# A change to a kernel

A Trainium2 kernel in raw Bass. Each change is traced through the code before it is run; then its result is given, and at the end why.

## The inputs

From the reference program:

~~~python
D_MODEL = 1024
BATCH = 1
SEQ = 128
DEPTH = 1
DEC_BATCH = 1
DEC_SEQ = 512
PAST_LEN = 256
GRID_W = 64
CONV_WIDTH = 512
CONV_K = 3
NA_HEADS = 8
NA_HEAD_DIM = 64
NA_WIDTH = NA_HEADS * NA_HEAD_DIM
WIN_H = 8
WIN_W = 16
COL_BLOCK = 16
COL_BAND = 32
PEER_HEADS = 8
PEER_KEY_DIM = 256
N_KEYS = 128
N_EXPERTS = N_KEYS * N_KEYS
PEER_TOPK = 16
PEER_BLOCK = 128
LN_EPS = 1e-5
NEG_INF = -1e30
ALPHA = (2 * DEPTH) ** 0.25
BETA = (8 * DEPTH) ** -0.25
IN_COLS = 3 * CONV_WIDTH + 3 * NA_WIDTH + 2 * D_MODEL
IN_SPLITS = (CONV_WIDTH, 2 * CONV_WIDTH, 3 * CONV_WIDTH,
             3 * CONV_WIDTH + NA_WIDTH, 3 * CONV_WIDTH + 2 * NA_WIDTH,
             3 * CONV_WIDTH + 3 * NA_WIDTH, 3 * CONV_WIDTH + 3 * NA_WIDTH + D_MODEL)
kernel_name = "hybrid_flow_shortconv_natten_peer_step"
_drawn_inputs = setup_inputs
def setup_inputs(seed: int = 0) -> dict:
    key = jax.random.key(seed)
    ks = jax.random.split(key, 24)
    def nrm(k, shape, s):
        return jax.random.normal(k, shape, jnp.float32) * s
    cache_shape = (DEC_BATCH, DEPTH, PAST_LEN, NA_HEADS, NA_HEAD_DIM)
    return {
        'x_prompt': nrm(ks[0], (BATCH, SEQ, D_MODEL), 1.0),
        'x_sample': nrm(ks[1], (DEC_BATCH, DEC_SEQ, D_MODEL), 1.0),
        'cache_k': nrm(ks[2], cache_shape, 1.0),
        'cache_v': nrm(ks[3], cache_shape, 1.0),
        'c': nrm(ks[4], (DEC_BATCH, D_MODEL), 1.0),
        'c_ctx': nrm(ks[5], (D_MODEL,), 1.0),
        'w_ada': nrm(ks[6], (DEPTH, D_MODEL, 6 * D_MODEL), 0.5 * D_MODEL ** -0.5),
        'b_ada': nrm(ks[7], (DEPTH, 6 * D_MODEL), 0.02),
        'w_in': nrm(ks[8], (DEPTH, D_MODEL, IN_COLS), D_MODEL ** -0.5),
        'conv_w': nrm(ks[9], (DEPTH, CONV_K, CONV_WIDTH), CONV_K ** -0.5),
        'w_conv_out': nrm(ks[10], (DEPTH, CONV_WIDTH, D_MODEL), CONV_WIDTH ** -0.5),
        'w_na_out': nrm(ks[11], (DEPTH, NA_WIDTH, D_MODEL), NA_WIDTH ** -0.5),
        'rpb': nrm(ks[12], (DEPTH, NA_HEADS, 2 * WIN_H - 1, 2 * WIN_W - 1), 0.1),
        'w_o': nrm(ks[13], (DEPTH, D_MODEL, D_MODEL), BETA * D_MODEL ** -0.5),
        'ln1_g': 1.0 + nrm(ks[14], (DEPTH, D_MODEL), 0.02),
        'ln1_b': nrm(ks[15], (DEPTH, D_MODEL), 0.02),
        'w_query': nrm(ks[16], (DEPTH, D_MODEL, PEER_HEADS * PEER_KEY_DIM), D_MODEL ** -0.5),
        'sub_keys': nrm(ks[17], (DEPTH, PEER_HEADS, 2, N_KEYS, PEER_KEY_DIM // 2), (PEER_KEY_DIM // 2) ** -0.5),
        'expert_u': nrm(ks[18], (DEPTH, N_EXPERTS, D_MODEL), D_MODEL ** -0.5),
        'expert_v': nrm(ks[19], (DEPTH, N_EXPERTS, D_MODEL), BETA),
        'ln2_g': 1.0 + nrm(ks[20], (DEPTH, D_MODEL), 0.02),
        'ln2_b': nrm(ks[21], (DEPTH, D_MODEL), 0.02),
    }
def setup_inputs(seed=0):
    import zlib
    import numpy as np
    out = dict(_drawn_inputs(seed))
    spreads = {}
    factors = {'cache_k': 7.762, 'cache_v': 6.773, 'rpb': 64.0, 'ln2_g': 8.702, 'ln2_b': 8.108}
    for name, (base, spread) in spreads.items():
        noise = np.random.default_rng([zlib.crc32(name.encode()), seed]).standard_normal(out[name].shape)
        drawn = base * np.exp(spread * noise) if base else spread * noise
        out[name] = __import__('jax').numpy.asarray(drawn.astype(out[name].dtype))
    for name, factor in factors.items():
        out[name] = (out[name] * factor).astype(out[name].dtype)
    return out
~~~

## The kernel

This version passes the check below. Parts that the changes do not touch are left out, as marked.

~~~python
from contextlib import ExitStack
import numpy as np
import concourse.bass as bass
from concourse import mybir
ALU = mybir.AluOpType
ACT = mybir.ActivationFunctionType
AX = mybir.AxisListType.X
F32 = mybir.dt.float32
U32 = mybir.dt.uint32
P = 128
D = 1024
KD = D // P
CTX, LAT = 128, 512
NT = CTX + LAT
TILES = NT // P
SECTIONS = ((0, CTX), (CTX, LAT))
GRID_W, ROWS = 64, 8
PAST = 256
HEADS, HD = 8, 64
WIN_W, COL_BLOCK, COL_BAND = 16, 16, 32
WIDE = COL_BLOCK + COL_BAND
BLOCKS = GRID_W // COL_BLOCK
RPB_H, RPB_W = 15, 31
PEER_HEADS, TOPK, NKEYS = 8, 16, 128
HK = PEER_HEADS * TOPK
CAND = TOPK * TOPK
GROUP = 8
GROUPS = HK // GROUP
SCALE = HD ** -0.5
ALPHA = 2.0 ** 0.25
EPS = 1e-5
NEG = -1e30
LOWEST = -3.0e38
HALF = 512
WSLOTS = 3
BAND_START = [min(max(j * COL_BLOCK - WIN_W // 2, 0), GRID_W - COL_BAND) for j in range(BLOCKS)]
MASK_OF = [0, 1, 1, 2]
def window_mask():
    m = np.zeros((P, 3, COL_BAND), np.float32)
    for j in (0, 1, 3):
        for p in range(P):
            q = j * COL_BLOCK + p % COL_BLOCK
            start = min(max(q - WIN_W // 2, 0), GRID_W - WIN_W)
            cols = BAND_START[j] + np.arange(COL_BAND)
            m[p, MASK_OF[j], (cols < start) | (cols >= start + WIN_W)] = NEG
    return m.reshape(P, 3 * COL_BAND)
def weight_loads():
    loads = [("ada", g) for g in range(4)]
    for n, g in enumerate(PROJ):
        loads.append(("in", g))
        if n < 4:
            loads += [("ada", 4 + 2 * n), ("ada", 5 + 2 * n)]
    loads.append(("in", 5))
    for s in range(2):
        for hf in range(2):
            loads += [("gconv", s, hf), ("gna", s, hf), ("branch", s, hf)]
        loads += [("out", s, 0), ("out", s, 1)]
        loads += [("query", s, g) for g in range(4)]
    return loads
PROJ = (0, 2, 1, 3, 4)
def mod_adds(g):
    return g + 1 if g < 4 else g + 2
# ... lines 63 to 66 left out
UNITS = units()
NU = len(UNITS)
def exps_upto(n):
    return 4 * (n + 1) if n < 2 else 8 + (n - 1)
def outputs_upto(n):
    return n + 1 if n < 2 else 2 + (n - 1) // 2
def out_block(n):
    return n if n < 2 else 2 + (n - 2) // 2
def backbone(nc, x_prompt, x_sample, xT, ck_T, cache_v, c_T, w_ada, b_ada, w_in, convw_T, w_conv_out,
             w_na_out, rpb_rows, w_o, ln1_g, ln1_b, w_query, sub_keys_T, expert_u, expert_v, ln2_g, ln2_b,
             ident_in, mask_in, iota_in, y_prompt, y_sample, new_k, new_v):
    mods_d = nc.dram_tensor("mods_d", (2, 6 * D), F32, kind="Internal").ap()
    x1_d = nc.dram_tensor("x1_d", (NT, D), F32, kind="Internal").ap()
    u2_d = nc.dram_tensor("u2_d", (NT, D), F32, kind="Internal").ap()
    def rows(prompt, sample, e):
        return prompt[0] if e == 0 else sample[0, (e - 1) * P:e * P, :]
    with ExitStack() as ctx:
        def sem(name):
            return ctx.enter_context(nc.semaphore(name))
        arena = ctx.enter_context(nc.sbuf_tensor("arena", [P, 52736], F32))
        psum = ctx.enter_context(nc.psum_tensor("psum", [P, 8 * HALF], F32))
        def bank(b, n=1):
            return psum[:, b * HALF:(b + n) * HALF]
        def at(off, *shape):
            n = int(np.prod(shape))
            v = arena[:, off:off + n]
            if len(shape) == 2:
                v = v.rearrange("p (a b) -> p a b", b=shape[1])
            if len(shape) == 3:
                v = v.rearrange("p (a b c) -> p a b c", b=shape[1], c=shape[2])
            return v
        W = [at(4096 * i, KD, HALF) for i in range(WSLOTS)]
        UT = at(12288, KD, NT)
        Aq, Bk, Cy = at(17408, 4, NT), at(19968, 4, NT), at(22528, 4, NT)
        MT = at(17408, KD, LAT)
        V = at(25088, TILES, HALF)
        VB = at(27648, 2 * BLOCKS, HALF)
        MODS = at(27648, 6 * D)[0:2, :]
        SG = [at(27648 + 1024 * i, 2, HALF) for i in range(2)]
        XB = [at(29696 + 1024 * i, D) for i in range(2)]
        CK = at(31744, 4, PAST)
        CV = at(32768, 2, HALF)
        XR = [at(31744 + 1024 * i, D) for i in range(2)]
        WB = at(33792, HEADS, ROWS, WIDE)
        U2 = [at(33792 + 1024 * i, D) for i in range(2)]
        YNA = at(36864, 4, NT)
        CT = at(36864, 4, NT)
        S = [at(39424 + HALF * i, HALF) for i in range(3)]
        PT = [at(40960 + HALF * i, HALF) for i in range(2)]
        PRM = [at(o, D) for o in (25088, 26112, 39424, 40448, 35840)]
        SK = at(41984, 2 * PEER_HEADS, NKEYS)
        QT = at(44032, 4, LAT)
        CANDS = at(27648, PEER_HEADS, CAND)
        EQ = at(29696, PEER_HEADS, CAND)
        IDN = at(46080, P)
        ZERO = at(46208, HALF)
        VAL = at(46720, TILES, 2 * PEER_HEADS * TOPK)
        IDX = at(48000, 2 * PEER_HEADS * TOPK).bitcast(U32)
        IDXF = at(48256, 2 * PEER_HEADS * TOPK)
        EID = at(48512, TILES, HK).bitcast(U32)
        GATE = at(49152, TILES, HK)
        MODT = at(49792, 16, 2)
        CONVW = at(49824, 4, 3)
        MASK = at(49836, 3, COL_BAND)
        IOTA = at(49932, TOPK)
        CT2 = at(49948, KD, 2)
        SIL = at(49964, KD, 2)
        NMAX = at(49980, 3, 4)
        RSUM = at(49992, 3, 4)
        RINV = at(50004, 3, 4)
        STAT = at(50016, 12)
        MV = at(50028, 2)
        RSTD = at(50030, 2)
        SMAX = at(50032, HK)
        AF = at(50160, HK)
        BF = at(50288, HK)
        POS = at(50416, HK).bitcast(U32)
        TOPS = at(50544, PEER_HEADS, TOPK)
        GSUM = at(50672, PEER_HEADS)
        DOT = at(50680, GROUP)
        GEL = at(50688, GROUP)
        WGT = at(50696, GROUP)
        RING = at(50704, GROUP).bitcast(U32)
        PA = at(50712, HK).bitcast(U32)
        PB = at(50840, HK).bitcast(U32)
        SW = at(50968, 4, NKEYS)
        KTOK = at(51480, HALF)
        I0 = at(51992, HK)
        I1 = at(52120, HK)
        UR = [at(1024 * i, D) for i in range(GROUP)]
        VR = [at(8192 + 1024 * i, D) for i in range(GROUP)]
        DG = [at(16384 + P * i, P) for i in range(GROUP)]
        U2B = [at(17408 + 1024 * i, D) for i in range(2)]
        X1B = [at(19456 + 1024 * i, D) for i in range(2)]
        PRM2 = [at(21504 + 1024 * i, D) for i in range(3)]
        YR = [at(25088 + 1024 * i, D) for i in range(2)]
# ... lines 163 to 181 left out
        q_done, q_out, ss_done, topk_step, pick_step, gexp_done = (
            sem("q_done"), sem("q_out"), sem("ss_done"), sem("topk_step"), sem("pick_step"), sem("gexp_done"))
        tile_in = [sem("tile_in0"), sem("tile_in1")]
        prm2_in, u_land, v_land = sem("prm2_in"), [sem(f"u_land{i}") for i in range(GROUP)], [
            sem(f"v_land{i}") for i in range(GROUP)]
        ring_ready, u_free, v_free, gelu_done, w_ready, diag_ready = (
            sem("ring_ready"), sem("u_free"), sem("v_free"), sem("gelu_done"), sem("w_ready"), sem("diag_ready"))
        zero_set, y_done, fin_step, fsqrt_done = (
            sem("zero_set"), sem("y_done"), sem("fin_step"), sem("fsqrt_done"))
        y_out = [sem("y_out0"), sem("y_out1")]
        loads = weight_loads()
# ... lines 193 to 211 left out
        def w_cols(w, c0, n=HALF):
            return w[:, c0:c0 + n].rearrange("(k p) n -> p k n", p=P)
        def all_stored(eng):
            for i in range(2):
                eng.wait_ge(store_out[i], 32 * len(range(i, TILES, 2)))
        block = ctx.enter_context(nc.Block())
        @block.sync
        def _(sp):
            for n, key in enumerate(loads):
                if n >= WSLOTS:
                    sp.wait_ge(*freed_by(loads[n - WSLOTS]))
                dst, done = W[n % WSLOTS], w_land[n % WSLOTS]
                kind = key[0]
                if kind == "ada":
                    sp.dma_start(dst, w_cols(w_ada[0], key[1] * HALF)).then_inc(done, 16)
                elif kind == "in":
                    sp.dma_start(dst, w_cols(w_in[0], key[1] * HALF)).then_inc(done, 16)
                elif kind == "gconv":
                    sp.dma_start(dst, w_cols(w_in[0], (6 + key[2]) * HALF)).then_inc(done, 16)
                elif kind == "gna":
                    sp.dma_start(dst, w_cols(w_in[0], (8 + key[2]) * HALF)).then_inc(done, 16)
                elif kind == "branch":
                    sp.dma_start(dst[:, 0:4, :], w_cols(w_conv_out[0], key[2] * HALF)).then_inc(done, 16)
                    sp.dma_start(dst[:, 4:8, :], w_cols(w_na_out[0], key[2] * HALF)).then_inc(done, 16)
                elif kind == "out":
                    sp.dma_start(dst, w_cols(w_o[0], key[2] * HALF)).then_inc(done, 16)
                else:
                    sp.dma_start(dst, w_cols(w_query[0], key[2] * HALF)).then_inc(done, 16)
            sp.wait_ge(pick_step, PICKS * TILES)
            sp.dma_start(PRM2[1], ln2_g[0:1, :].partition_broadcast(P)).then_inc(prm2_in, 16)
            sp.dma_start(PRM2[2], ln2_b[0:1, :].partition_broadcast(P)).then_inc(prm2_in, 16)
            sp.dma_start(PRM2[0], mods_d[0:1, 5 * D:6 * D].partition_broadcast(P)).then_inc(prm2_in, 16)
            all_stored(sp)
            for e in range(TILES):
                if e >= 2:
                    sp.wait_ge(fin_step, FIN * (e - 1))
                sp.dma_start(U2B[e % 2], u2_d[e * P:(e + 1) * P, :]).then_inc(tile_in[e % 2], 16)
                sp.dma_start(X1B[e % 2], x1_d[e * P:(e + 1) * P, :]).then_inc(tile_in[e % 2], 16)
                if e >= 1:
                    sp.wait_ge(fin_step, FIN * e)
                    sp.dma_start(rows(y_prompt, y_sample, e - 1), YR[(e - 1) % 2]).then_inc(y_out[(e - 1) % 2], 16)
                if e == 1:
                    sp.dma_start(PRM2[0], mods_d[1:2, 5 * D:6 * D].partition_broadcast(P)).then_inc(prm2_in, 16)
            sp.wait_ge(fin_step, FIN * TILES)
            sp.dma_start(rows(y_prompt, y_sample, TILES - 1), YR[(TILES - 1) % 2]).then_inc(y_out[(TILES - 1) % 2], 16)
            for i in range(2):
                sp.wait_ge(y_out[i], 16 * len(range(i, TILES, 2)))
            sp.wait_ge(cache_out, 32)
        def store_tile(pool, e):
            pool.wait_ge(ln_step, LNS * (e + 1))
            pool.dma_start(x1_d[e * P:(e + 1) * P, :], XR[e % 2]).then_inc(store_out[e % 2], 16)
            pool.dma_start(u2_d[e * P:(e + 1) * P, :], U2[e % 2]).then_inc(store_out[e % 2], 16)
        @block.gpsimd
        def _(pool):
# ... lines 266 to 318 left out
            pool.wait_ge(pick_step, PICKS * TILES)
            pool.wait_ge(q_out, 32)
            all_stored(pool)
            for e in range(TILES):
                with pool.Fori(0, GROUPS) as g:
                    for hb in range(2):
                        first = GROUP * GROUPS * e + GROUP * g + (GROUP // 2) * hb
                        pool.wait_ge(u_free, first + GROUP // 2)
                        pool.wait_ge(v_free, first + GROUP // 2)
                        own = slice((GROUP // 2) * hb, (GROUP // 2) * (hb + 1))
                        pool.tensor_copy(RING[:, own], EID[:, e, bass.ds(GROUP * g + (GROUP // 2) * hb, GROUP // 2)]
                                         ).then_inc(ring_ready, 1)
                        pool.wait_ge(ring_ready, 1)
                        pool.sem_clear(ring_ready)
                        for b in range(own.start, own.stop):
                            pool.indirect_dma_start(UR[b], None, expert_u[0], bass.IndirectOffsetOnAxis(
                                ap=RING[:, b:b + 1], axis=0)).then_inc(u_land[b], 16)
                        for b in range(own.start, own.stop):
                            pool.indirect_dma_start(VR[b], None, expert_v[0], bass.IndirectOffsetOnAxis(
                                ap=RING[:, b:b + 1], axis=0)).then_inc(v_land[b], 16)
        @block.tensor
        def _(pe):
            def ada(g):
                w = weights(pe, ("ada", g))
                if g >= 2:
                    pe.wait_ge(mod_added, mod_adds(g - 2))
                for k in range(KD):
                    mm = pe.matmul(bank(6 + g % 2)[0:2, :], SIL[:, k, :], w[:, k, :], start=k == 0, stop=k == KD - 1)
                mm.then_inc(ada_done, 1)
# ... lines 348 to 513 left out
            pe.wait_ge(zero_set, 1)
            for e in range(TILES):
# ... lines 516 to 520 left out
                if e == 0:
                    mm.then_inc(v_free, GROUP)
                with pe.Fori(0, GROUPS) as g:
                    for b in range(GROUP):
                        pe.wait_ge(v_land[b], 16 * GROUPS * e + 16 * g + 16)
                        pe.wait_ge(diag_ready, HK * e + GROUP * g + (b + 1))
                        for hf in range(2):
                            mm = pe.matmul(y[:, hf * HALF:(hf + 1) * HALF], DG[b], VR[b][:, hf * HALF:(hf + 1) * HALF],
                                           start=False, stop=False)
                        mm.then_inc(v_free, 1)
# ... lines 531 to 534 left out
        def _(act):
# ... lines 536 to 576 left out
            def take_turned(n):
                act.wait_ge(pt_done, n + 1)
                if n >= 2:
                    act.wait_ge(pv_done, n - 1)
                act.activation(PT[n % 2], bank(2 + n % 2), ACT.Copy).then_inc(pt_out, 1)
# ... lines 582 to 604 left out
            for s, (t0, n_tok) in enumerate(SECTIONS):
# ... lines 606 to 621 left out
                for f in range(16 * s, 16 * s + 16):
                    act.wait_ge(q_done, f + 1)
                    qg = f // 4
                    if qg >= 1:
                        act.wait_ge(ss_done, qg if s == 0 or qg == 4 else 4 + 4 * (qg - 4))
                    act.activation(QT[:, f % 4, 0:n_tok], bank(f % 2)[:, 0:n_tok], ACT.Copy).then_inc(q_out, 1)
                for e in tiles:
                    act.wait_ge(pick_step, PICKS * e + SUB_AT)
                    act.activation(SMAX, SMAX, ACT.Exp).then_inc(gexp_done, 1)
            for e in range(TILES):
                def groups(lo, hi):
                    with act.Fori(lo, hi) as g:
                        at_g = HK * e + GROUP * g
                        act.wait_ge(u_free, at_g + 2 * GROUP)
                        act.activation(GEL, DOT, ACT.Gelu).then_inc(gelu_done, 1)
                        act.wait_ge(w_ready, GROUPS * e + g + 1)
                        for b in range(GROUP):
                            act.wait_ge(v_free, at_g + (b + 1))
                            act.activation(DG[b], IDN, ACT.Copy, scale=WGT[:, b:b + 1]).then_inc(diag_ready, 1)
                groups(0, 2)
                if e >= 1:
                    act.wait_ge(fin_step, FIN * (e - 1) + 6)
                    act.activation(RSTD[:, 0:1], MV[:, 1:2], ACT.Sqrt).then_inc(fsqrt_done, 1)
                groups(2, GROUPS)
            act.wait_ge(fin_step, FIN * (TILES - 1) + 6)
            act.activation(RSTD[:, 0:1], MV[:, 1:2], ACT.Sqrt).then_inc(fsqrt_done, 1)
        @block.vector
        def _(dve):
            def layer_norm(step, base, out, gain, shift, sqrt_sem, sqrt_count):
                for hf in range(2):
                    dve.bn_stats(STAT[:, 6 * hf:6 * hf + 6], out[:, hf * HALF:(hf + 1) * HALF]).then_inc(step, 1)
                dve.wait_ge(step, base + 2)
                dve.bn_aggr(MV, STAT).then_inc(step, 1)
                dve.wait_ge(step, base + 3)
                dve.tensor_scalar(MV[:, 1:2], MV[:, 1:2], EPS, None, ALU.add).then_inc(step, 1)
                dve.wait_ge(sqrt_sem, sqrt_count)
                dve.reciprocal(RSTD[:, 1:2], RSTD[:, 0:1]).then_inc(step, 1)
                dve.wait_ge(step, base + 5)
                dve.tensor_scalar(out, out, MV[:, 0:1], RSTD[:, 1:2], ALU.subtract, ALU.mult).then_inc(step, 1)
                dve.wait_ge(step, base + 6)
                dve.tensor_tensor(out, out, gain, ALU.mult).then_inc(step, 1)
                dve.wait_ge(step, base + 7)
                dve.tensor_tensor(out, out, shift, ALU.add).then_inc(step, 1)
# ... lines 665 to 732 left out
            def normalise(n):
                parts = 4 if UNITS[n][0] == "ctx" else 1
                dve.wait_ge(exp_done, exps_upto(n))
                dve.reciprocal(RINV[:, n % 3, 0:parts], RSUM[:, n % 3, 0:parts]).then_inc(recip_done, 1)
                dve.wait_ge(recip_done, n + 1)
                for i in range(parts):
                    v = S[n % 3][:, i * (HALF // parts):(i + 1) * (HALF // parts)]
                    dve.tensor_scalar(v, v, RINV[:, n % 3, i:i + 1], None, ALU.mult).then_inc(norm_done, 1)
# ... lines 741 to 745 left out
            def route(e):
                base = PICKS * e
                val = VAL[:, e, :].rearrange("p (h s k) -> p h s k", s=2, k=TOPK)
                idxf = IDXF.rearrange("p (h s k) -> p h s k", s=2, k=TOPK)
                cube = [P, PEER_HEADS, TOPK, TOPK]
                dve.wait_ge(topk_step, 80 if e == 0 else 400)
                if e >= 1:
                    dve.wait_ge(pick_step, base)
                step = [base]
                def done(ins):
                    step[0] += 1
                    ins.then_inc(pick_step, 1)
                def settle():
                    dve.wait_ge(pick_step, step[0])
                cands = CANDS.rearrange("p h (a b) -> p h a b", b=TOPK)
                eq = EQ.rearrange("p h (a b) -> p h a b", b=TOPK)
                done(dve.tensor_tensor(cands, val[:, :, 0, :].unsqueeze(3).to_broadcast(cube),
                                       val[:, :, 1, :].unsqueeze(2).to_broadcast(cube), ALU.add))
                done(dve.tensor_copy(IDXF, IDXS[e]))
                settle()
                pos = POS.rearrange("p (h k) -> p h k", k=TOPK)
                for lo in (0, 8):
                    for h in range(PEER_HEADS):
                        done(dve.max(TOPS[:, h, lo:lo + 8], CANDS[:, h, :]))
                    settle()
                    for h in range(PEER_HEADS):
                        done(dve.max_index(pos[:, h, lo:lo + 8], TOPS[:, h, lo:lo + 8], CANDS[:, h, :]))
                    settle()
                    if lo == 0:
                        for h in range(PEER_HEADS):
                            done(dve.match_replace(CANDS[:, h, :], TOPS[:, h, 0:8], CANDS[:, h, :], LOWEST))
                        settle()
                smax = SMAX.rearrange("p (h k) -> p h k", k=TOPK)
                done(dve.tensor_tensor(smax, TOPS, TOPS[:, :, 0:1].to_broadcast([P, PEER_HEADS, TOPK]), ALU.subtract))
                assert step[0] == base + SUB_AT
                done(dve.tensor_scalar(PA, POS, 4, None, ALU.logical_shift_right))
                done(dve.tensor_scalar(PB, POS, TOPK - 1, None, ALU.bitwise_and))
                settle()
                done(dve.tensor_copy(AF, PA))
                done(dve.tensor_copy(BF, PB))
                settle()
                iota = IOTA.unsqueeze(1).unsqueeze(1).to_broadcast(cube)
                for side, digit, res in ((0, AF, I0), (1, BF, I1)):
                    d4 = digit.rearrange("p (h k) -> p h k", k=TOPK).unsqueeze(3).to_broadcast(cube)
                    done(dve.tensor_tensor(eq, d4, iota, ALU.is_equal))
                    settle()
                    done(dve.tensor_tensor(eq, eq, idxf[:, :, side, :].unsqueeze(2).to_broadcast(cube), ALU.mult))
                    settle()
                    done(dve.tensor_reduce(res.rearrange("p (h k) -> p h k", k=TOPK), eq, AX, ALU.add))
                    settle()
                done(dve.scalar_tensor_tensor(EID[:, e, :], I0, float(NKEYS), I1, ALU.mult, ALU.add))
                dve.wait_ge(gexp_done, e + 1)
                done(dve.tensor_reduce(GSUM, smax, AX, ALU.add))
                settle()
                done(dve.reciprocal(GSUM, GSUM))
                settle()
                done(dve.tensor_tensor(GATE[:, e, :].rearrange("p (h k) -> p h k", k=TOPK), smax,
                                       GSUM.unsqueeze(2).to_broadcast([P, PEER_HEADS, TOPK]), ALU.mult))
                assert step[0] == base + PICKS, step[0] - base
            IDXS = [IDX] + [at(33792 + 256 * i, 2 * PEER_HEADS * TOPK).bitcast(U32) for i in range(4)]
            for s, (t0, n_tok) in enumerate(SECTIONS):
# ... lines 807 to 833 left out
                for qg in range(4):
                    for tl, e in enumerate(tiles):
# ... lines 836 to 844 left out
                        def best(c, lo):
                            o = (4 * qg + c) * TOPK + lo
                            return slice(o, o + 8)
                        for lo in (0, 8):
# ... lines 849 to 855 left out
                            if lo == 0:
                                for c in range(4):
                                    dve.match_replace(SW[:, c, :], VAL[:, e, best(c, 0)], sc[:, c * P:(c + 1) * P], LOWEST
                                                      ).then_inc(topk_step, 1)
                                dve.wait_ge(topk_step, 20 * si + 12)
                for e in tiles:
                    route(e)
            def finish(e):
                base = FIN * e
                yr = YR[e % 2]
                dve.wait_ge(y_done, e + 1)
                dve.wait_ge(prm2_in, 48 if e == 0 else 64)
                if e >= 2:
                    dve.wait_ge(y_out[e % 2], 16 * (e // 2))
                dve.tensor_tensor(yr, bank(4 + 2 * (e % 2), 2), PRM2[0], ALU.mult).then_inc(fin_step, 1)
                dve.wait_ge(fin_step, base + 1)
                dve.scalar_tensor_tensor(yr, X1B[e % 2], ALPHA, yr, ALU.mult, ALU.add).then_inc(fin_step, 1)
                dve.wait_ge(fin_step, base + 2)
                layer_norm(fin_step, base + 2, yr, PRM2[1], PRM2[2], fsqrt_done, e + 1)
            dve.wait_ge(pick_step, PICKS * TILES)
            dve.memset(DOT, 0.0).then_inc(u_free, GROUP)
            dve.wait_ge(u_free, GROUP)
            for e in range(TILES):
                dve.wait_ge(tile_in[e % 2], 32 * (e // 2 + 1))
                def groups(lo, hi):
                    with dve.Fori(lo, hi) as g:
                        for b in range(GROUP):
                            dve.wait_ge(u_land[b], 16 * GROUPS * e + 16 * g + 16)
                            dve.tensor_tensor_reduce(UR[b], UR[b], U2B[e % 2], 1.0, 0.0, ALU.mult, ALU.add,
                                                     DOT[:, b:b + 1]).then_inc(u_free, 1)
                        dve.wait_ge(gelu_done, GROUPS * e + g + 1)
                        dve.tensor_tensor(WGT, GEL, GATE[:, e, bass.ds(GROUP * g, GROUP)], ALU.mult).then_inc(w_ready, 1)
                groups(0, 2)
                if e >= 1:
                    finish(e - 1)
                groups(2, GROUPS)
            finish(TILES - 1)
LNS = 12
FIN = 10
SUB_AT = 2 + 5 * PEER_HEADS + 1
PICKS = SUB_AT + 4 + 6 + 4
_OUTS = [((1, CTX, D), "y_prompt"), ((1, LAT, D), "y_sample"), ((1, 1, CTX, HEADS, HD), "new_k"),
         ((1, 1, CTX, HEADS, HD), "new_v")]
def kernel(**inputs):
# ... lines 900 to 906 left out
    laid = {
# ... lines 908 to 918 left out
        "iota_in": _np.tile(_np.arange(TOPK, dtype=_np.float32), (P, 1)),
    }
    nc = _bacc.Bacc("TRN2", target_bir_lowering=False, num_devices=1)
    arrays, args = {}, []
    for name, a in laid.items():
        a = _np.ascontiguousarray(a)
        arrays[f"in_{name}_dram"] = a
        args.append(nc.dram_tensor(f"in_{name}_dram", a.shape, _mybir.dt.from_np(a.dtype), kind="ExternalInput").ap())
    for shape, name in _OUTS:
        args.append(nc.dram_tensor(f"out_{name}_dram", shape, F32, kind="ExternalOutput").ap())
# ... lines 929 to 932 left out
~~~

## The check

Each version is built for the chip and then run in the instruction-level simulator with its race detector on. The run must end, and the outputs must be finite and agree with the reference within bounds. A version can fail by a data race, a semaphore race, a deadlock, NaN or inf, wrong values, a read of memory that it has not written, or a refusal by the build. The simulator fills memory that was never written with NaN and refuses most reads of bytes that still belong to an earlier tile. The race detector takes semaphore waits and drains, with what follows from them, as order. Queue order serves between TensorE's matmuls and transposes, except in the row-tile case below; on another engine it does not order a compute instruction's write after an earlier compute instruction's read, whatever the distance. It also counts as data races, when nothing orders them, two engines on one PSUM bank and 32-partition quadrant, reads included; two matmuls from different row tiles of one tiling mode into one bank and quadrant; and two Pool instructions in which different Q7 cores both read or both write the same 16 partitions, the cores being counted from each operand's start partition. A wait on an engine's compute instruction covers its earlier compute instructions. Most reads of SBUF or PSUM bytes last written under another tensor's name are refused, padding included.

## Change 1, to the kernel above

~~~diff
--- before.py
+++ after.py
@@ -33,6 +33,8 @@
 LOWEST = -3.0e38
 HALF = 512
 WSLOTS = 3
+QUAD = P // 4
+LAG = 2
 BAND_START = [min(max(j * COL_BLOCK - WIN_W // 2, 0), GRID_W - COL_BAND) for j in range(BLOCKS)]
 MASK_OF = [0, 1, 1, 2]
 def window_mask():
@@ -74,7 +76,8 @@
     return n if n < 2 else 2 + (n - 2) // 2
 def backbone(nc, x_prompt, x_sample, xT, ck_T, cache_v, c_T, w_ada, b_ada, w_in, convw_T, w_conv_out,
              w_na_out, rpb_rows, w_o, ln1_g, ln1_b, w_query, sub_keys_T, expert_u, expert_v, ln2_g, ln2_b,
-             ident_in, mask_in, iota_in, y_prompt, y_sample, new_k, new_v):
+             ident_in, mask_in, iota_in, pickrow_in,
+             y_prompt, y_sample, new_k, new_v):
     mods_d = nc.dram_tensor("mods_d", (2, 6 * D), F32, kind="Internal").ap()
     x1_d = nc.dram_tensor("x1_d", (NT, D), F32, kind="Internal").ap()
     u2_d = nc.dram_tensor("u2_d", (NT, D), F32, kind="Internal").ap()
@@ -83,7 +86,7 @@
     with ExitStack() as ctx:
         def sem(name):
             return ctx.enter_context(nc.semaphore(name))
-        arena = ctx.enter_context(nc.sbuf_tensor("arena", [P, 52736], F32))
+        arena = ctx.enter_context(nc.sbuf_tensor("arena", [P, 53184], F32))
         psum = ctx.enter_context(nc.psum_tensor("psum", [P, 8 * HALF], F32))
         def bank(b, n=1):
             return psum[:, b * HALF:(b + n) * HALF]
@@ -144,9 +147,7 @@
         TOPS = at(50544, PEER_HEADS, TOPK)
         GSUM = at(50672, PEER_HEADS)
         DOT = at(50680, GROUP)
-        GEL = at(50688, GROUP)
-        WGT = at(50696, GROUP)
-        RING = at(50704, GROUP).bitcast(U32)
+        NUM = [at(50688 + GROUP * i, GROUP).bitcast(U32) for i in range(2)]
         PA = at(50712, HK).bitcast(U32)
         PB = at(50840, HK).bitcast(U32)
         SW = at(50968, 4, NKEYS)
@@ -155,10 +156,16 @@
         I1 = at(52120, HK)
         UR = [at(1024 * i, D) for i in range(GROUP)]
         VR = [at(8192 + 1024 * i, D) for i in range(GROUP)]
-        DG = [at(16384 + P * i, P) for i in range(GROUP)]
+        EIDT = [at(16384 + P * i, P).bitcast(U32) for i in range(2)]
+        WT = [at(16640 + P * i, P) for i in range(2)]
+        WTOK = at(16896, HK)
         U2B = [at(17408 + 1024 * i, D) for i in range(2)]
         X1B = [at(19456 + 1024 * i, D) for i in range(2)]
         PRM2 = [at(21504 + 1024 * i, D) for i in range(3)]
+        DOTS = [at(27136 + HK * i, HK) for i in range(2)]
+        WCOL = [at(27392, 4, QUAD), at(27520, 4, QUAD)]
+        PICKROW = at(35840, QUAD, QUAD)
+        EIDF = [at(52248 + HK * i, HK) for i in range(2)]
         YR = [at(25088 + 1024 * i, D) for i in range(2)]
         w_land = [sem(f"w_land{i}") for i in range(WSLOTS)]
         consts_in, x_in, bias_in, ctx_in = sem("consts_in"), sem("x_in"), sem("bias_in"), sem("ctx_in")
@@ -181,14 +188,16 @@
             sem("wo_done"), sem("ln_step"), sem("sqrt_done"), sem("ut_done"), sem("ut_out"))
         q_done, q_out, ss_done, topk_step, pick_step, gexp_done = (
             sem("q_done"), sem("q_out"), sem("ss_done"), sem("topk_step"), sem("pick_step"), sem("gexp_done"))
-        tile_in = [sem("tile_in0"), sem("tile_in1")]
+        x1_in, u2_in = [sem("x1_in0"), sem("x1_in1")], [sem("u2_in0"), sem("u2_in1")]
         prm2_in, u_land, v_land = sem("prm2_in"), [sem(f"u_land{i}") for i in range(GROUP)], [
             sem(f"v_land{i}") for i in range(GROUP)]
-        ring_ready, u_free, v_free, gelu_done, w_ready, diag_ready = (
-            sem("ring_ready"), sem("u_free"), sem("v_free"), sem("gelu_done"), sem("w_ready"), sem("diag_ready"))
+        num_ready, u_free, v_free, dots_out, cols_ready = (
+            sem("num_ready"), sem("u_free"), sem("v_free"), sem("dots_out"), sem("cols_ready"))
+        gelu_done, weighed, rank_done, rank_out = sem("gelu_done"), sem("weighed"), sem("rank_done"), sem("rank_out")
         zero_set, y_done, fin_step, fsqrt_done = (
             sem("zero_set"), sem("y_done"), sem("fin_step"), sem("fsqrt_done"))
         y_out = [sem("y_out0"), sem("y_out1")]
+        pick_in = sem("pick_in")
         loads = weight_loads()
         slot_of = {key: n % WSLOTS for n, key in enumerate(loads)}
         counts, landed = [0] * WSLOTS, {}
@@ -237,23 +246,39 @@
                     sp.dma_start(dst, w_cols(w_o[0], key[2] * HALF)).then_inc(done, 16)
                 else:
                     sp.dma_start(dst, w_cols(w_query[0], key[2] * HALF)).then_inc(done, 16)
-            sp.wait_ge(pick_step, PICKS * TILES)
+            def load_u2(e):
+                if e >= 2:
+                    sp.wait_ge(u_free, HK * (e - 1) + GROUP)
+                sp.dma_start(U2B[e % 2], u2_d[e * P:(e + 1) * P, :]).then_inc(u2_in[e % 2], 16)
+            def load_x1(e):
+                if e >= 2:
+                    sp.wait_ge(fin_step, FIN * (e - 1))
+                sp.dma_start(X1B[e % 2], x1_d[e * P:(e + 1) * P, :]).then_inc(x1_in[e % 2], 16)
+            def second_gate(s):
+                sp.dma_start(PRM2[0], mods_d[s:s + 1, 5 * D:6 * D].partition_broadcast(P)).then_inc(prm2_in, 16)
+            def store_y(e):
+                sp.wait_ge(fin_step, FIN * (e + 1))
+                sp.dma_start(rows(y_prompt, y_sample, e), YR[e % 2]).then_inc(y_out[e % 2], 16)
+            sp.wait_ge(q_done, 32)
+            all_stored(sp)
+            load_u2(0)
+            sp.dma_start(PICKROW, pickrow_in.partition_broadcast(P)).then_inc(pick_in, 16)
+            load_u2(1)
+            load_x1(0)
+            load_x1(1)
             sp.dma_start(PRM2[1], ln2_g[0:1, :].partition_broadcast(P)).then_inc(prm2_in, 16)
             sp.dma_start(PRM2[2], ln2_b[0:1, :].partition_broadcast(P)).then_inc(prm2_in, 16)
-            sp.dma_start(PRM2[0], mods_d[0:1, 5 * D:6 * D].partition_broadcast(P)).then_inc(prm2_in, 16)
-            all_stored(sp)
-            for e in range(TILES):
-                if e >= 2:
-                    sp.wait_ge(fin_step, FIN * (e - 1))
-                sp.dma_start(U2B[e % 2], u2_d[e * P:(e + 1) * P, :]).then_inc(tile_in[e % 2], 16)
-                sp.dma_start(X1B[e % 2], x1_d[e * P:(e + 1) * P, :]).then_inc(tile_in[e % 2], 16)
-                if e >= 1:
-                    sp.wait_ge(fin_step, FIN * e)
-                    sp.dma_start(rows(y_prompt, y_sample, e - 1), YR[(e - 1) % 2]).then_inc(y_out[(e - 1) % 2], 16)
-                if e == 1:
-                    sp.dma_start(PRM2[0], mods_d[1:2, 5 * D:6 * D].partition_broadcast(P)).then_inc(prm2_in, 16)
-            sp.wait_ge(fin_step, FIN * TILES)
-            sp.dma_start(rows(y_prompt, y_sample, TILES - 1), YR[(TILES - 1) % 2]).then_inc(y_out[(TILES - 1) % 2], 16)
+            second_gate(0)
+            load_u2(2)
+            load_u2(3)
+            store_y(0)
+            second_gate(1)
+            load_x1(2)
+            load_u2(4)
+            for e in range(1, TILES):
+                store_y(e)
+                if e + 2 < TILES:
+                    load_x1(e + 2)
             for i in range(2):
                 sp.wait_ge(y_out[i], 16 * len(range(i, TILES, 2)))
             sp.wait_ge(cache_out, 32)
@@ -316,26 +341,46 @@
                     if e >= 2:
                         store_tile(pool, e - 1)
                 store_tile(pool, 0 if s == 0 else TILES - 1)
-            pool.wait_ge(pick_step, PICKS * TILES)
             pool.wait_ge(q_out, 32)
             all_stored(pool)
+            def numbers(side, table, b0, source):
+                own = slice(b0, b0 + 4)
+                pool.tensor_copy(NUM[side][:, own], source).then_inc(num_ready, 1)
+                pool.wait_ge(num_ready, 1)
+                pool.sem_clear(num_ready)
+                for b in range(b0, b0 + 4):
+                    slot, land = ((UR[b], u_land[b]), (VR[b], v_land[b]))[side]
+                    pool.indirect_dma_start(slot, None, table[0], bass.IndirectOffsetOnAxis(
+                        ap=NUM[side][:, b:b + 1], axis=0)).then_inc(land, 16)
+            def stretch(n, u=None, v=None):
+                with pool.Fori(0, n) as g:
+                    for b0 in (0, 4):
+                        if u:
+                            e, g0 = u
+                            pool.wait_ge(u_free, GROUP * g + (HK * e + GROUP * g0 + b0 + 4))
+                            numbers(0, expert_u, b0, EID[:, e, bass.ds(GROUP * g + (GROUP * g0 + b0), 4)])
+                        if v:
+                            e, g0 = v
+                            pool.wait_ge(v_free, GROUP * g + (HK * e + GROUP * g0 + b0 + 4))
+                            numbers(1, expert_v, b0, EIDT[e % 2][:, bass.ds(GROUP * g + (GROUP * g0 + b0), 4)])
+                            w = WT[e % 2][:, bass.ds(GROUP * g + (GROUP * g0 + b0), 4)]
+                            row = PICKROW[:, bass.ds(2 * g + (2 * g0 + b0 // 4), 1), :]
+                            pool.tensor_tensor(WCOL[b0 // 4], w.unsqueeze(2).to_broadcast([P, 4, QUAD]),
+                                               row.to_broadcast([P, 4, QUAD]), ALU.mult).then_inc(cols_ready, 1)
+            def routed(e):
+                pool.wait_ge(pick_step, PICKS * (e + 1))
+            stretch(GROUPS, u=(0, 0))
+            routed(1)
+            stretch(LAG, u=(1, 0))
+            pool.wait_ge(pick_in, 16)
             for e in range(TILES):
-                with pool.Fori(0, GROUPS) as g:
-                    for hb in range(2):
-                        first = GROUP * GROUPS * e + GROUP * g + (GROUP // 2) * hb
-                        pool.wait_ge(u_free, first + GROUP // 2)
-                        pool.wait_ge(v_free, first + GROUP // 2)
-                        own = slice((GROUP // 2) * hb, (GROUP // 2) * (hb + 1))
-                        pool.tensor_copy(RING[:, own], EID[:, e, bass.ds(GROUP * g + (GROUP // 2) * hb, GROUP // 2)]
-                                         ).then_inc(ring_ready, 1)
-                        pool.wait_ge(ring_ready, 1)
-                        pool.sem_clear(ring_ready)
-                        for b in range(own.start, own.stop):
-                            pool.indirect_dma_start(UR[b], None, expert_u[0], bass.IndirectOffsetOnAxis(
-                                ap=RING[:, b:b + 1], axis=0)).then_inc(u_land[b], 16)
-                        for b in range(own.start, own.stop):
-                            pool.indirect_dma_start(VR[b], None, expert_v[0], bass.IndirectOffsetOnAxis(
-                                ap=RING[:, b:b + 1], axis=0)).then_inc(v_land[b], 16)
+                pool.wait_ge(rank_out, 2 * (e + 1))
+                more = e + 1 < TILES
+                stretch(GROUPS - LAG, u=(e + 1, LAG) if more else None, v=(e, 0))
+                more = e + 2 < TILES
+                if more:
+                    routed(e + 2)
+                stretch(LAG, u=(e + 2, 0) if more else None, v=(e, GROUPS - LAG))
         @block.tensor
         def _(pe):
             def ada(g):
@@ -511,7 +556,16 @@
                             mm = pe.matmul(bank(2 + si % 2)[:, c * P:(c + 1) * P], QT[:, c, tl * P:(tl + 1) * P],
                                            SK[:, 4 * qg + c, :], start=True, stop=True)
                         mm.then_inc(ss_done, 1)
+            def rank(e):
+                pe.wait_ge(pick_step, PICKS * (e + 1))
+                if e >= 1:
+                    pe.wait_ge(rank_out, 2 * e)
+                pe.transpose(bank(2)[:, 0:P], EIDF[e % 2], IDN).then_inc(rank_done, 1)
+                pe.wait_ge(weighed, e + 1)
+                pe.transpose(bank(3)[:, 0:P], WTOK, IDN).then_inc(rank_done, 1)
             pe.wait_ge(zero_set, 1)
+            pe.wait_ge(topk_step, 400)
+            rank(0)
             for e in range(TILES):
                 y = bank(4 + 2 * (e % 2), 2)
                 if e >= 2:
@@ -520,14 +574,22 @@
                     mm = pe.matmul(y[:, hf * HALF:(hf + 1) * HALF], ZERO[:, 0:P], ZERO, start=True, stop=False)
                 if e == 0:
                     mm.then_inc(v_free, GROUP)
-                with pe.Fori(0, GROUPS) as g:
-                    for b in range(GROUP):
-                        pe.wait_ge(v_land[b], 16 * GROUPS * e + 16 * g + 16)
-                        pe.wait_ge(diag_ready, HK * e + GROUP * g + (b + 1))
-                        for hf in range(2):
-                            mm = pe.matmul(y[:, hf * HALF:(hf + 1) * HALF], DG[b], VR[b][:, hf * HALF:(hf + 1) * HALF],
-                                           start=False, stop=False)
-                        mm.then_inc(v_free, 1)
+                def groups(lo, hi):
+                    with pe.Fori(lo, hi) as g:
+                        for b0 in (0, 4):
+                            pe.wait_ge(cols_ready, 2 * g + (2 * GROUPS * e + b0 // 4 + 1))
+                            for j in range(4):
+                                pe.wait_ge(v_land[b0 + j], 16 * GROUPS * e + 16 * g + 16)
+                            for hf in range(2):
+                                for j in range(4):
+                                    mm = pe.matmul(y[QUAD * j:QUAD * (j + 1), hf * HALF:(hf + 1) * HALF],
+                                                   WCOL[b0 // 4][:, j, :], VR[b0 + j][:, hf * HALF:(hf + 1) * HALF],
+                                                   start=False, stop=False, tile_position=(0, QUAD * j))
+                            mm.then_inc(v_free, 4)
+                groups(0, GROUPS - 1)
+                if e + 1 < TILES:
+                    rank(e + 1)
+                groups(GROUPS - 1, GROUPS)
                 for hf in range(2):
                     mm = pe.matmul(y[:, hf * HALF:(hf + 1) * HALF], ZERO[:, 0:P], ZERO, start=False, stop=True)
                 mm.then_inc(y_done, 1)
@@ -602,6 +664,9 @@
                     take_turned(n - 2)
                 if n >= 3:
                     take_out(n - 3)
+            def gate_exponents(e):
+                act.wait_ge(pick_step, PICKS * e + SUB_AT)
+                act.activation(SMAX, SMAX, ACT.Exp).then_inc(gexp_done, 1)
             for s, (t0, n_tok) in enumerate(SECTIONS):
                 for i in range(8):
                     d = 8 * s + i
@@ -625,26 +690,27 @@
                     if qg >= 1:
                         act.wait_ge(ss_done, qg if s == 0 or qg == 4 else 4 + 4 * (qg - 4))
                     act.activation(QT[:, f % 4, 0:n_tok], bank(f % 2)[:, 0:n_tok], ACT.Copy).then_inc(q_out, 1)
-                for e in tiles:
-                    act.wait_ge(pick_step, PICKS * e + SUB_AT)
-                    act.activation(SMAX, SMAX, ACT.Exp).then_inc(gexp_done, 1)
+                if s == 0:
+                    gate_exponents(0)
+            def deviation(e):
+                act.wait_ge(fin_step, FIN * e + 6)
+                act.activation(RSTD[:, 0:1], MV[:, 1:2], ACT.Sqrt).then_inc(fsqrt_done, 1)
             for e in range(TILES):
-                def groups(lo, hi):
-                    with act.Fori(lo, hi) as g:
-                        at_g = HK * e + GROUP * g
-                        act.wait_ge(u_free, at_g + 2 * GROUP)
-                        act.activation(GEL, DOT, ACT.Gelu).then_inc(gelu_done, 1)
-                        act.wait_ge(w_ready, GROUPS * e + g + 1)
-                        for b in range(GROUP):
-                            act.wait_ge(v_free, at_g + (b + 1))
-                            act.activation(DG[b], IDN, ACT.Copy, scale=WGT[:, b:b + 1]).then_inc(diag_ready, 1)
-                groups(0, 2)
+                if e + 1 < TILES:
+                    gate_exponents(e + 1)
+                act.wait_ge(dots_out, GROUPS * (e + 1))
                 if e >= 1:
-                    act.wait_ge(fin_step, FIN * (e - 1) + 6)
-                    act.activation(RSTD[:, 0:1], MV[:, 1:2], ACT.Sqrt).then_inc(fsqrt_done, 1)
-                groups(2, GROUPS)
-            act.wait_ge(fin_step, FIN * (TILES - 1) + 6)
-            act.activation(RSTD[:, 0:1], MV[:, 1:2], ACT.Sqrt).then_inc(fsqrt_done, 1)
+                    act.wait_ge(rank_done, 2 * e)
+                act.activation(WTOK, DOTS[e % 2], ACT.Gelu).then_inc(gelu_done, 1)
+                for n, (dst, b) in enumerate(((EIDT[e % 2], 2), (WT[e % 2], 3))):
+                    act.wait_ge(rank_done, 2 * e + n + 1)
+                    if e >= 2:
+                        act.wait_ge(v_free, HK * (e - 1) + GROUP)
+                    act.activation(dst.rearrange("p (i j) -> p j i", j=4),
+                                   bank(b)[:, 0:P].rearrange("p (j i) -> p j i", j=4), ACT.Copy).then_inc(rank_out, 1)
+                if e >= 1:
+                    deviation(e - 1)
+            deviation(TILES - 1)
         @block.vector
         def _(dve):
             def layer_norm(step, base, out, gain, shift, sqrt_sem, sqrt_count):
@@ -743,15 +809,16 @@
                     window(n)
                 if n >= 1:
                     normalise(n - 1)
-            def route(e):
+            def route(e, part):
                 base = PICKS * e
                 val = VAL[:, e, :].rearrange("p (h s k) -> p h s k", s=2, k=TOPK)
                 idxf = IDXF.rearrange("p (h s k) -> p h s k", s=2, k=TOPK)
                 cube = [P, PEER_HEADS, TOPK, TOPK]
-                dve.wait_ge(topk_step, 80 if e == 0 else 400)
-                if e >= 1:
-                    dve.wait_ge(pick_step, base)
-                step = [base]
+                if part == 0:
+                    dve.wait_ge(topk_step, 80 if e == 0 else 400)
+                    if e >= 1:
+                        dve.wait_ge(pick_step, base)
+                step = [base if part == 0 else base + SUB_AT]
                 def done(ins):
                     step[0] += 1
                     ins.then_inc(pick_step, 1)
@@ -759,25 +826,27 @@
                     dve.wait_ge(pick_step, step[0])
                 cands = CANDS.rearrange("p h (a b) -> p h a b", b=TOPK)
                 eq = EQ.rearrange("p h (a b) -> p h a b", b=TOPK)
-                done(dve.tensor_tensor(cands, val[:, :, 0, :].unsqueeze(3).to_broadcast(cube),
-                                       val[:, :, 1, :].unsqueeze(2).to_broadcast(cube), ALU.add))
-                done(dve.tensor_copy(IDXF, IDXS[e]))
-                settle()
                 pos = POS.rearrange("p (h k) -> p h k", k=TOPK)
-                for lo in (0, 8):
-                    for h in range(PEER_HEADS):
-                        done(dve.max(TOPS[:, h, lo:lo + 8], CANDS[:, h, :]))
+                smax = SMAX.rearrange("p (h k) -> p h k", k=TOPK)
+                if part == 0:
+                    done(dve.tensor_tensor(cands, val[:, :, 0, :].unsqueeze(3).to_broadcast(cube),
+                                           val[:, :, 1, :].unsqueeze(2).to_broadcast(cube), ALU.add))
+                    done(dve.tensor_copy(IDXF, IDXS[e]))
                     settle()
-                    for h in range(PEER_HEADS):
-                        done(dve.max_index(pos[:, h, lo:lo + 8], TOPS[:, h, lo:lo + 8], CANDS[:, h, :]))
-                    settle()
-                    if lo == 0:
+                    for lo in (0, 8):
                         for h in range(PEER_HEADS):
-                            done(dve.match_replace(CANDS[:, h, :], TOPS[:, h, 0:8], CANDS[:, h, :], LOWEST))
+                            done(dve.max(TOPS[:, h, lo:lo + 8], CANDS[:, h, :]))
                         settle()
-                smax = SMAX.rearrange("p (h k) -> p h k", k=TOPK)
-                done(dve.tensor_tensor(smax, TOPS, TOPS[:, :, 0:1].to_broadcast([P, PEER_HEADS, TOPK]), ALU.subtract))
-                assert step[0] == base + SUB_AT
+                        for h in range(PEER_HEADS):
+                            done(dve.max_index(pos[:, h, lo:lo + 8], TOPS[:, h, lo:lo + 8], CANDS[:, h, :]))
+                        settle()
+                        if lo == 0:
+                            for h in range(PEER_HEADS):
+                                done(dve.match_replace(CANDS[:, h, :], TOPS[:, h, 0:8], CANDS[:, h, :], LOWEST))
+                            settle()
+                    done(dve.tensor_tensor(smax, TOPS, TOPS[:, :, 0:1].to_broadcast([P, PEER_HEADS, TOPK]), ALU.subtract))
+                    assert step[0] == base + SUB_AT
+                    return
                 done(dve.tensor_scalar(PA, POS, 4, None, ALU.logical_shift_right))
                 done(dve.tensor_scalar(PB, POS, TOPK - 1, None, ALU.bitwise_and))
                 settle()
@@ -794,6 +863,9 @@
                     done(dve.tensor_reduce(res.rearrange("p (h k) -> p h k", k=TOPK), eq, AX, ALU.add))
                     settle()
                 done(dve.scalar_tensor_tensor(EID[:, e, :], I0, float(NKEYS), I1, ALU.mult, ALU.add))
+                if e >= 2:
+                    dve.wait_ge(rank_done, 2 * e - 3)
+                done(dve.scalar_tensor_tensor(EIDF[e % 2], I0, float(NKEYS), I1, ALU.mult, ALU.add))
                 dve.wait_ge(gexp_done, e + 1)
                 done(dve.tensor_reduce(GSUM, smax, AX, ALU.add))
                 settle()
@@ -858,13 +930,15 @@
                                     dve.match_replace(SW[:, c, :], VAL[:, e, best(c, 0)], sc[:, c * P:(c + 1) * P], LOWEST
                                                       ).then_inc(topk_step, 1)
                                 dve.wait_ge(topk_step, 20 * si + 12)
-                for e in tiles:
-                    route(e)
+                if s == 0:
+                    route(0, 0)
+                    route(0, 1)
             def finish(e):
                 base = FIN * e
                 yr = YR[e % 2]
                 dve.wait_ge(y_done, e + 1)
                 dve.wait_ge(prm2_in, 48 if e == 0 else 64)
+                dve.wait_ge(x1_in[e % 2], 16 * (e // 2 + 1))
                 if e >= 2:
                     dve.wait_ge(y_out[e % 2], 16 * (e // 2))
                 dve.tensor_tensor(yr, bank(4 + 2 * (e % 2), 2), PRM2[0], ALU.mult).then_inc(fin_step, 1)
@@ -872,28 +946,38 @@
                 dve.scalar_tensor_tensor(yr, X1B[e % 2], ALPHA, yr, ALU.mult, ALU.add).then_inc(fin_step, 1)
                 dve.wait_ge(fin_step, base + 2)
                 layer_norm(fin_step, base + 2, yr, PRM2[1], PRM2[2], fsqrt_done, e + 1)
-            dve.wait_ge(pick_step, PICKS * TILES)
             dve.memset(DOT, 0.0).then_inc(u_free, GROUP)
             dve.wait_ge(u_free, GROUP)
+            def groups(e, lo, hi):
+                with dve.Fori(lo, hi) as g:
+                    for b in range(GROUP):
+                        dve.wait_ge(u_land[b], 16 * GROUPS * e + 16 * g + 16)
+                        dve.tensor_tensor_reduce(UR[b], UR[b], U2B[e % 2], 1.0, 0.0, ALU.mult, ALU.add,
+                                                 DOT[:, b:b + 1]).then_inc(u_free, 1)
+                    dve.wait_ge(u_free, GROUP * g + (HK * e + 2 * GROUP))
+                    dve.tensor_copy(DOTS[e % 2][:, bass.ds(GROUP * g, GROUP)], DOT).then_inc(dots_out, 1)
+                    dve.wait_ge(dots_out, GROUPS * e + g + 1)
             for e in range(TILES):
-                dve.wait_ge(tile_in[e % 2], 32 * (e // 2 + 1))
-                def groups(lo, hi):
-                    with dve.Fori(lo, hi) as g:
-                        for b in range(GROUP):
-                            dve.wait_ge(u_land[b], 16 * GROUPS * e + 16 * g + 16)
-                            dve.tensor_tensor_reduce(UR[b], UR[b], U2B[e % 2], 1.0, 0.0, ALU.mult, ALU.add,
-                                                     DOT[:, b:b + 1]).then_inc(u_free, 1)
-                        dve.wait_ge(gelu_done, GROUPS * e + g + 1)
-                        dve.tensor_tensor(WGT, GEL, GATE[:, e, bass.ds(GROUP * g, GROUP)], ALU.mult).then_inc(w_ready, 1)
-                groups(0, 2)
-                if e >= 1:
-                    finish(e - 1)
-                groups(2, GROUPS)
+                dve.wait_ge(u2_in[e % 2], 16 * (e // 2 + 1))
+                groups(e, 0, 4)
+                if e >= 2:
+                    finish(e - 2)
+                if e + 1 < TILES:
+                    groups(e, 4, 7)
+                    route(e + 1, 0)
+                    groups(e, 7, 11)
+                    route(e + 1, 1)
+                    groups(e, 11, GROUPS)
+                else:
+                    groups(e, 4, GROUPS)
+                dve.wait_ge(gelu_done, e + 1)
+                dve.tensor_tensor(WTOK, WTOK, GATE[:, e, :], ALU.mult).then_inc(weighed, 1)
+            finish(TILES - 2)
             finish(TILES - 1)
 LNS = 12
 FIN = 10
 SUB_AT = 2 + 5 * PEER_HEADS + 1
-PICKS = SUB_AT + 4 + 6 + 4
+PICKS = SUB_AT + 4 + 6 + 5
 _OUTS = [((1, CTX, D), "y_prompt"), ((1, LAT, D), "y_sample"), ((1, 1, CTX, HEADS, HD), "new_k"),
          ((1, 1, CTX, HEADS, HD), "new_v")]
 def kernel(**inputs):
@@ -917,6 +1001,7 @@
         "expert_u": i["expert_u"], "expert_v": i["expert_v"], "ln2_g": i["ln2_g"], "ln2_b": i["ln2_b"],
         "ident_in": _np.eye(P, dtype=_np.float32), "mask_in": window_mask(),
         "iota_in": _np.tile(_np.arange(TOPK, dtype=_np.float32), (P, 1)),
+        "pickrow_in": _np.eye(QUAD, dtype=_np.float32).reshape(1, QUAD, QUAD),
     }
     nc = _bacc.Bacc("TRN2", target_bir_lowering=False, num_devices=1)
     arrays, args = {}, []
~~~

### Trace

1. Hunks in order.
 - Constants QUAD=32 and LAG=2; new argument `pickrow_in`, placed after `iota_in`.
 - Arena 52736 → 53184 words.
 - GEL, WGT, RING and DG go. NUM, EIDT, WT, WTOK, DOTS, WCOL, PICKROW and EIDF come.
 - `tile_in` splits into `x1_in` and `u2_in`; new `num_ready`, `dots_out`, `cols_ready`, `weighed`, `rank_done`, `rank_out`, `pick_in`.
 - SP: loads start after `q_done` 32 and `all_stored`.
 - Pool: u and v gathers are separated, and Pool builds WCOL.
 - PE: `rank` transposes into banks 2 and 3; the sums become 32-column matmuls.
 - ACT: one Gelu per tile, then two rearranged copies.
 - DVE: `route` is split and interleaved with the dots; `finish` runs later; PICKS +1.

2. Space. 53184·4 = 212,736 bytes per partition. The Trainium skill gives about 208 KiB usable, so fewer than 256 bytes remain. EIDF ends at 52248+256 = 52504, inside the arena. The total fits; small builder constants are not visible.

3. Overlaps among live buffers. VR ends at 16384; EIDT is 16384–16640, WT to 16896, WTOK to 17024, U2B from 17408. YR ends at 27136, DOTS at 27392, the WCOL pair at 27648, where CANDS starts. EQ ends at 31744. IDXS[1..4] hold 33792–34816, and PICKROW holds 35840–36864. Delayed routing therefore keeps its inputs.

4. Do the new addresses collide with the earlier phase? EIDT, WT and WTOK lie in UT, whose query reads end at `q_done` 32; ACT has waited for that count. PICKROW lies on PRM[4] and U2B/X1B on MT; SP waits `q_done` 32 and `all_stored`, and the stores wait on `ln_step`. DOTS and WCOL lie in V, finished before those layer norms. Some early readers sit in omitted lines (mix, project, window); the printed waits follow those phases.

5. Routing counts. SUB_AT = 43. Part 1 has 4 digit operations, 6 for the sides, then EID, EIDF, GSUM, reciprocal and GATE = 5, so PICKS = 58 and the assert holds. Part 1 starts its count at base+43. POS was settled before the subtraction, and SMAX is read only after `gexp_done`. EIDF[e%2] waits `rank_done` 2e−3: tile e−2's first transpose is number 2(e−2)+1 = 2e−3, the same.

6. Removed pick wait: can Pool read EID[0] early? Pool first waits `u_free` 4. That comes from `dve.memset(DOT, 0.0).then_inc(u_free, GROUP)`, after route(0) on DVE, and a wait on an engine's compute instruction covers its earlier compute instructions. Later tiles use `routed(1)` and `routed(e + 2)`.

7. U ring. For half n Pool waits 4n+4, while `u_free` is 8 plus finished dots. So 4(n−1) dots are done, which is every half through n−2, the previous user of that slot and of NUM[0]. For n=0 the memset suffices; n=2 needs half 0; the last n=159 needs through 157. `num_ready` is raised, awaited and cleared on Pool alone.

8. DOT reuse. After group g of tile e the count is 8+128e+8g+8, exactly the wait `GROUP * g + (HK * e + 2 * GROUP)`. The copy is followed by `dots_out` 16e+g+1, which guards the next write of DOT. DOTS[e%2] returns two tiles later, behind `gelu_done`. SP's `load_u2(e)` waits 128(e−1)+8, all dots through tile e−2.

9. V ring. The zero matmul gives `v_free` 8 once; each half adds 4 on its last matmul. Half n again needs halves through n−2, freeing VR, NUM[1] and WCOL[n%2]. The Trainium skill says matmuls complete in program order, so an increment on the last one covers eight. PE waits `cols_ready` 2g+32e+1 or +2, one per Pool product: half 0 needs 1, half 159 needs 160.

10. Mapping. The transpose puts pick on the partition and token on the column. The ACT destination index 4i+j receives source 32j+i. Half i therefore gathers tokens i, 32+i, 64+i and 96+i. `row` is identity row i, so WCOL[:, j, :] has only column i filled, and the output is partition 32j+i. At i=0 these are tokens 0, 32, 64, 96; at i=31, tokens 31, 63, 95, 127. The sum over 128 picks is the required one. Expert numbers below 16384 are exact in fp32 before the u32 write.

11. Column tiles. Stationary is [128,32], moving [128,512], output partitions 32j with `tile_position=(0, QUAD * j)`. The Trainium skill says an output's start partition gives the column tile, at 0/32/64/96. All use the same full row tile and different quadrants, so the row-tile collision rule is not met. The full zero matmuls set the bits on all four quadrants first, and `start=False` then adds.

12. Ranking. rank(0) waits `topk_step` 400, ending DVE reads of banks 2 and 3. rank(e) waits `rank_out` 2e, so ACT has read both banks. WTOK is rewritten only after `rank_done` 2e. EIDT/WT for e≥2 wait `v_free` 128(e−1)+8, which is tile e−2 complete, Pool's reads included through `cols_ready` and `v_land`. GATE is behind later DVE waits.

13. Can the engines form a cycle? Tile 0: Pool fills all U(0); DVE routes 1 midway, ACT supplies its exponent, then Gelu; `weighed` 1 lets PE finish rank(0), and `rank_out` 2 releases Pool. Before that Pool gathers U(1) groups 0–1, consumed by DVE after `weighed` 1.

14. Middle tile: PE stops before tile 1's last group for `weighed` 3. DVE tile 2 needs U(2), whose groups 2–15 are supplied by Pool beside V(1) groups 0–13, which PE takes before stopping. Its finish(0) needs `y_done` 1, already given, and deviation(0), which ACT reaches after tile 1's copies. No return edge appears. A bank-reuse wait before PE tile 2 (its lines left out) would concern tile 0; rank(2) already follows finish(0).

15. Last tile: PE tile 3 passes rank(4) on `weighed` 5; Pool gathers V(4) alone; finish(3) and finish(4) meet deviation(3) and deviation(4) in order.

16. SP: load_u2(2), load_u2(3), store_y(0), second_gate(1), load_x1(2), load_u2(4). store_y(0) needs finish(0) in DVE tile 2, whose U2B is already loaded. finish(1) needs `prm2_in` 64 in tile 3, issued by then. x1(3) follows store_y(1), x1(4) follows store_y(2); both precede their finish. PRM2[0] is replaced only after `fin_step` 10.

17. Pool legality: both product operands and the output are SBUF, start at partition 0 and span 128, so each core keeps its own partitions. PICKROW is awaited through `pick_in` 16.

18. Weighing: no ordering or arithmetic fault was found. The riskiest access is Pool's rewrite of WCOL while PE may still read it; `pool.wait_ge(v_free, GROUP * g + (HK * e + GROUP * g0 + b0 + 4))` closes it. The residual risks are the small margin and the omitted lines. The forecast is a pass.

Verdict before the run: it passes the check (chance of passing: 80 in 100).

### Result

The version passed the check.

## Why change 1 passed

A near version failed with a data race:

~~~text
PsumBankConflict: PSUM bank conflict (core 0): PE WRITE(psum) and the earlier DVE READ(psum) both use PSUM bank 2, partitions 0-31, and nothing orders them: the earlier instruction is DVE instruction #741 and engine PE is only synchronized with DVE instructions through #737.
Prior Instruction I-5991 : DVE Max out=[dt.float32@arena_set+47728:[[53184, 128], [1, 8]]] in=[dt.float32@psum_set+1408:[[4096, 128], [1, 128]]]  update:S[topk_step]++1
[cut]
~~~

From that version to this one:

~~~diff
--- before.py
+++ after.py
@@ -565,4 +565,5 @@
                 pe.transpose(bank(3)[:, 0:P], WTOK, IDN).then_inc(rank_done, 1)
             pe.wait_ge(zero_set, 1)
+            pe.wait_ge(topk_step, 400)
             rank(0)
             for e in range(TILES):
~~~

The change adds two transposes per tile, in `rank`, on PSUM banks 2 and 3: `pe.transpose(bank(2)[:, 0:P], EIDF[e % 2], IDN)` and, after `weighed`, the transpose of WTOK into `bank(3)`. Those banks also hold the query scores, `bank(2 + si % 2)`, which DVE reads with `max` and `match_replace`. Inside `rank(0)` the first transpose waits only for `pick_step` of tile 0. That count is complete once route(0) ends, and route(0) runs after section 0's scores, before section 1's are read. So `pick_step` says nothing about DVE's later reads of bank 2.

The line `pe.wait_ge(topk_step, 400)` closes this: 400 is the count that `route` itself awaits for the later tiles, so all score reads are behind it.

The near version lacks only that line. Its message is a PE write against an earlier DVE read of bank 2, partitions 0-31, by a `Max` that updates `topk_step`, DVE instruction #741, while PE is synchronized only through #737. The printed part of the message does not name PE's write; the write to bank 2 that the added line holds back is the transpose of EIDF in `rank(0)`. The rule comes from the check and the PSUM page: two engines on one bank and quadrant must be ordered, reads included.

On a chip. No chip run of this version is shown, and a pass in the simulator leaves that open.

The trace in hindsight. The forecast was right. Step 12 decided it: "rank(0) waits `topk_step` 400, ending DVE reads of banks 2 and 3" names the very line that the near version lacks. The recounts of PICKS (58), the U and V rings and `rank_done` 2e−3 hold. Steps 4 and 14 rested partly on left-out lines: early readers in mix, project and window, and PE's wait before reusing an accumulator bank. The pass settles the doubts on space and early overlaps for the build and simulator; step 18 ranked the WCOL rewrite as riskiest, whereas the near run shows the bank 2 reuse was the exposed place.

To carry over. When a change gives PSUM banks a new writer, check that its first write waits on the last reads by the banks' former user, not merely on the data it consumes; a count raised midway through that user's work does not cover its later reads.
